# A change to a kernel

A Trainium2 kernel in Tile for eight cores. Each change is traced through the code before it is run; then its result is given, and at the end why.

## The inputs

From the reference program:

~~~python
D_MODEL = 1024
BATCH = 1
SEQ = 256
DEPTH = 2
N_A_LAYERS = DEPTH // 2
N_B_LAYERS = DEPTH - N_A_LAYERS
HEAD_DIM = 64
SB_HEADS = D_MODEL // HEAD_DIM
NSA_HEADS = D_MODEL // HEAD_DIM
NSA_KV_HEADS = 4
NSA_GROUP = NSA_HEADS // NSA_KV_HEADS
N_BRANCHES = 3
ROPE_DIMS = HEAD_DIM // 4
ROPE_THETA = 500000.0
D_FF = -(-8 * D_MODEL // (3 * 256)) * 256
Q_BLOCK = 128
SEL_Q_BLOCK = 64
CMP_BLOCK = 32
CMP_STRIDE = 16
CMP_HIDDEN = 4 * HEAD_DIM
SEL_BLOCK = 64
N_SEL = 8
N_LOCAL_SEL = 2
WINDOW = 512
EPS = 1e-6
NEG = -1e30
FORCE = 1e4
kernel_name = 'hybrid_stickbreak_nsa_yoco'
_drawn_inputs = setup_float32
def setup_float32(seed: int = 0) -> dict:
    key = jax.random.key(0)
    ks = jax.random.split(key, 22)
    f32 = jnp.float32
    def dense(k, shape):
        return jax.random.normal(k, shape, f32) * shape[-2] ** -0.5
    def gain(k, shape):
        return 1.0 + 0.02 * jax.random.normal(k, shape, f32)
    H, G, Dh = NSA_HEADS, NSA_KV_HEADS, HEAD_DIM
    return {
        'x': jax.random.normal(ks[0], (BATCH, SEQ, D_MODEL), f32),
        'ffn1_norm': gain(ks[1], (DEPTH, D_MODEL)),
        'ffn1_w_in': dense(ks[2], (DEPTH, D_MODEL, 2 * D_FF)),
        'ffn1_w_out': dense(ks[3], (DEPTH, D_FF, D_MODEL)),
        'mix_norm': gain(ks[4], (DEPTH, D_MODEL)),
        'ffn2_norm': gain(ks[5], (DEPTH, D_MODEL)),
        'ffn2_w_in': dense(ks[6], (DEPTH, D_MODEL, 2 * D_FF)),
        'ffn2_w_out': dense(ks[7], (DEPTH, D_FF, D_MODEL)),
        'sb_w_qkv': dense(ks[8], (N_A_LAYERS, D_MODEL, 3 * SB_HEADS * Dh)),
        'sb_w_out': dense(ks[9], (N_A_LAYERS, SB_HEADS * Dh, D_MODEL)),
        'kv_norm': gain(ks[10], (D_MODEL,)),
        'nsa_w_kv': dense(ks[11], (D_MODEL, 2 * N_BRANCHES * G * Dh)),
        'nsa_k_norm': gain(ks[12], (N_BRANCHES, Dh)),
        'cmp_pos_k': 0.1 * jax.random.normal(ks[13], (CMP_BLOCK, Dh), f32),
        'cmp_pos_v': 0.1 * jax.random.normal(ks[14], (CMP_BLOCK, Dh), f32),
        'cmp_k_w1': dense(ks[15], (CMP_BLOCK * Dh, CMP_HIDDEN)),
        'cmp_k_w2': dense(ks[16], (CMP_HIDDEN, Dh)),
        'cmp_v_w1': dense(ks[17], (CMP_BLOCK * Dh, CMP_HIDDEN)),
        'cmp_v_w2': dense(ks[18], (CMP_HIDDEN, Dh)),
        'nsa_w_in': dense(ks[19], (N_B_LAYERS, D_MODEL, H * Dh + N_BRANCHES * H)),
        'nsa_q_norm': gain(ks[20], (N_B_LAYERS, Dh)),
        'nsa_w_out': dense(ks[21], (N_B_LAYERS, H * Dh, D_MODEL)),
    }
def setup_float32(seed=0):
    import zlib
    import numpy as np
    out = dict(_drawn_inputs(seed))
    spreads = {}
    factors = {'ffn1_norm': 4.698,
     'mix_norm': 4.026,
     'ffn2_norm': 5.656,
     'kv_norm': 8.0,
     'nsa_k_norm': 8.0,
     'cmp_pos_k': 8.0,
     'cmp_pos_v': 23.049,
     'nsa_q_norm': 8.0}
    for name, (base, spread) in spreads.items():
        noise = np.random.default_rng([zlib.crc32(name.encode()), seed]).standard_normal(out[name].shape)
        drawn = base * np.exp(spread * noise) if base else spread * noise
        out[name] = __import__('jax').numpy.asarray(drawn.astype(out[name].dtype))
    for name, factor in factors.items():
        out[name] = (out[name] * factor).astype(out[name].dtype)
    return out
def setup_inputs():
    return {k: jnp.asarray(v).astype(jnp.bfloat16) for k, v in setup_float32(0).items()}
~~~

## The kernel

This version passes the check below. Parts that the changes do not touch are left out, as marked.

~~~python
import numpy as np
import concourse.bass as bass
from concourse import mybir
F32 = mybir.dt.float32
F16 = mybir.dt.float16
BF = mybir.dt.bfloat16
ALU = mybir.AluOpType
ACTF = mybir.ActivationFunctionType
AX = mybir.AxisListType
EPS = 1e-6
NEG = -1e30
T = 128
# ... lines 13 to 17 left out
def _tables():
    inv = (np.float32(500000.0) ** (-np.arange(0, 16, 2, dtype=np.float32) / np.float32(16))).astype(np.float32)
    p = np.arange(128)
    tab = np.zeros((128, 242), np.float32)
    for i, pos in enumerate((p, p + 128, p * 16 + 31)):
        ang = pos.astype(np.float32)[:, None] * inv[None, :]
        c, s = np.cos(ang), np.sin(ang)
        tab[:, 64 * i:64 * i + 64] = 1.0
        tab[:, 64 * i:64 * i + 16] = np.concatenate([c, c], axis=1)
        tab[:, 192 + 16 * i:208 + 16 * i] = np.concatenate([-s, s], axis=1)
    tab[:, 240] = (p >= 31) * 0.5
    tab[:, 241] = 0.5
    msk = np.zeros((128, 128 * 2 + 32), np.float32)
    t = p[:, None]
    s = p[None, :]
    msk[:, 0:128] = np.where(s >= t, NEG, 0.0)
    msk[:, 128:256] = np.where(s > t, NEG, 0.0)
# ... lines 35 to 41 stand in the diff
        self.make, self.shape, self.dt, self.tile = make, shape, dt, None
        self.users = 0
        self.perm = False
    @property
    def t(self):
        if self.tile is None:
            self.tile = self.make(self.shape, self.dt)
        return self.tile
class _Plan:
    LAT = {"PE": 195, "DVE": 130, "ACT": 140, "POOL": 75, "LINK": 420, "EXT": 0}
    def __init__(self):
        self.ops, self.lastw, self.readers = [], {}, {}
        self.ch = 0
    def op(self, eng, dur, fn, r=(), w=(), lead=0):
        i = len(self.ops)
        bank = lambda k: k[0] if isinstance(k, tuple) and isinstance(k[0], _PT) else k
        r, w = list(dict.fromkeys(map(bank, r))), list(dict.fromkeys(map(bank, w)))
        preds, banks = set(), set()
        for k in r:
            if k in self.lastw:
                preds.add(self.lastw[k])
            rd = self.readers.setdefault(k, [])
            if isinstance(k, _PT):
                preds.update(x for x in rd if self.ops[x]["eng"] != eng)
            rd.append(i)
        for k in w:
            if k in self.lastw:
                preds.add(self.lastw[k])
            preds.update(x for x in self.readers.get(k, ()) if x != i)
            self.lastw[k] = i
            self.readers[k] = []
        for k in tuple(r) + tuple(w):
            if isinstance(k, _PT) and not k.perm:
                banks.add(k)
        for b in banks:
            b.users += 1
        self.ops.append(dict(eng=eng, dur=dur, fn=fn, preds=preds, banks=banks, lead=lead, ch=self.ch, w=[str(x)[-40:] for x in w]))
    def schedule(self, prio, nbanks, window):
# ... lines 80 to 90 left out
        while True:
# ... lines 92 to 117 left out
            for x in succ[i]:
                lat = (0 if eng == "PE" else 65) if ops[x]["eng"] == eng else self.LAT[eng]
# ... lines 120 to 127 left out
    def emit(self, nbanks, filler=None):
# ... lines 129 to 138 left out
        rng = np.random.default_rng(7)
        base = np.array(rank)
        first = np.array([o["ch"] == 0 for o in ops]) * 1.0
# ... lines 142 to 157 left out
        for est, i in order:
            if ops[i]["eng"] == "PE":
# ... lines 160 to 166 left out
def kernel(tc, ins, outs):
# ... lines 168 to 172 left out
    mb = np.concatenate([msk_np, np.eye(128, dtype=np.float32)], axis=1).astype(ml_dtypes.bfloat16)
    msk_d = nc.inline_tensor(mb, name="k_msk")
    id16_d = nc.inline_tensor(np.eye(128).astype(np.float16), name="k_id16")
    G = [list(range(8))]
    from contextlib import ExitStack
    with ExitStack() as es:
        W = es.enter_context(tc.sbuf_pool(name="w", bufs=1))
        R = es.enter_context(tc.sbuf_pool(name="recv", bufs=1))
        PS = es.enter_context(tc.psum_pool(name="ps", bufs=7))
# ... lines 182 to 184 left out
        def mkps(shape, dt):
            return PS.tile(shape, dt, name="ps", tag="ps")
        def ps(shape, dt=F32):
            return _PT(mkps, shape, dt)
        temps = {}
        def tmp(name, shape, dt):
            if name not in temps:
                temps[name] = W.tile(shape, dt, name=name)
            return temps[name]
        def D(n, k=1.04):
            return 70 + k * n
        def A(n, extra=0):
            return 55 + 0.84 * n + extra
        def M(passes, cols):
            return passes * max(30, cols * 0.515)
# ... lines 200 to 248 left out
        id16 = W.tile([128, 128], F16, name="id16")
        idbf = W.tile([128, 128], BF, name="idbf")
        gA_rows = W.tile([8, 128], BF, name="gA_rows")
        gO_rows = W.tile([8, 128], BF, name="gO_rows")
        msk = W.tile([128, 288], BF, name="msk")
# ... lines 254 to 257 left out
        load(act, idbf[:], msk_d[:, 288:416], "idbf", 0)
        load(act, gA_rows[:], ins["ffn1_norm"][0].rearrange("(k p) -> k p", p=128), "gA_rows", 0)
        load(act, id16[:], id16_d[:, :], "id16", 0)
# ... lines 261 to 267 left out
        def load_in(L, name, l):
            if L != "B1":
                wtile(L, "win")
            src = ins[name][l].rearrange("(k p) f -> p k f", p=128)
# ... lines 272 to 275 left out
        def load_out(L, name, l):
            if L != "B1":
                wtile(L, "wout")
            src = ins[name][l]
# ... lines 280 to 309 left out
        for dst, src in ((0, 2), (1, 4), (2, 3), (3, 5), (4, 0), (5, 1)):
# ... lines 311 to 314 left out
        gq = W.tile([128, 1, 64], BF, name="gq")
        small(gq[:], ins["nsa_q_norm"][:, :].partition_broadcast(128), "gq")
        w1, w2 = {}, {}
        posin = W.tile([32, 2, 2, 64], BF, name="posin")
        for i, s in enumerate("kv"):
            w1[s] = W.tile([128, 16, 256], BF, name="w1" + s)
            src = ins[f"cmp_{s}_w1"].rearrange("(j p) f -> p j f", p=128)
            for q in range(4):
                load(sp, w1[s][:, 4 * q:4 * q + 4, :], src[:, 4 * q:4 * q + 4, :], "w1" + s if q == 3 else None, 0.8)
            w2[s] = W.tile([128, 2, 64], BF, name="w2" + s)
# ... lines 325 to 354 left out
        def bcast(dst, src, tsrc, tdst, us, after=None, **kw):
            def go():
                s = next(semit)
                inc = cc.remote_dma_broadcast_einops(dst, src(), remote_sem=s, **kw)
# ... lines 359 to 373 left out
        op("DVE", 100, lambda: dve.tensor_copy(out=idf[:], in_=idbf[:]), r=["idbf"], w=["idf"])
        m2, rcol = {}, {}
        hA0 = [W.tile([128, 8, T], F16, name=f"hA0{c}") for c in range(2)]
        def a0_in(c):
            plan.ch = c
            pt = [ps([128, 4, T], BF), ps([128, 4, T], BF)]
            for q in range(2):
                def tr(q=q):
                    for k in range(4 * q, 4 * q + 4):
                        pe.transpose(pt[q].t[:, k % 4, :], xn_in[:, c, k * 128:(k + 1) * 128], idbf[:])
                op("PE", M(4, 105), tr, r=[f"x{c}", "idbf"], w=[(pt[q], 0)])
            op("DVE", D(512), lambda: dve.tensor_tensor(out=hA0[c][:, 0:4, :], in0=pt[0].t[:], in1=gA[:, 0:4].unsqueeze(2).to_broadcast([128, 4, T]), op=ALU.mult),
               r=[(pt[0], 0), "gA"], w=[("hA0", c, 0)])
            def second():
                for k in range(4):
                    act.activation(out=hA0[c][:, 4 + k, :], in_=pt[1].t[:, k, :], func=ACTF.Copy, scale=gA[:, 4 + k:5 + k])
            if c == 0:
                op("ACT", 4 * A(T, 93), second, r=[(pt[1], 0), "gA"], w=[("hA0", c, 1)])
            else:
                op("DVE", D(512), lambda: dve.tensor_tensor(out=hA0[c][:, 4:8, :], in0=pt[1].t[:], in1=gA[:, 4:8].unsqueeze(2).to_broadcast([128, 4, T]), op=ALU.mult),
                   r=[(pt[1], 0), "gA"], w=[("hA0", c, 1)])
# ... lines 395 to 397 left out
            op("ACT", A(1024, 90), lambda: act.activation(out=junk[:].rearrange("p k t -> p (k t)"), in_=xn_in[:, c, :], func=ACTF.Square, scale=1.0 / 16, accum_out=ms[:]), r=[f"x{c}"], w=[("ms", c)] + [("y", c, q) for q in range(2)])
            op("DVE", D(1), lambda: dve.tensor_scalar(out=m2["A0", c][:], in0=ms[:], scalar1=4 * EPS, scalar2=None, op0=ALU.add), r=[("ms", c)], w=[("m2", "A0", c)])
        def setup2():
            pg2 = ps([128, 8], BF)
            op("PE", 60, lambda: pe.transpose(pg2.t[:], gO_rows[:], idbf[0:8, 0:8]), r=["gO_rows", "idbf"], w=[(pg2, 0)])
            op("ACT", 80, lambda: act.copy(out=gO[:], in_=pg2.t[:]), r=[(pg2, 0)], w=["gO"])
        def stat(L, c):
            if L != "A0":
                m2[L, c] = tmp(f"m2{L}{c}", [128, 1], F32)
                op("DVE", D(8), lambda: dve.reduce_sum(out=m2[L, c][:], in_=ssx[L, c][:, :, 0], axis=AX.X), r=[("ssx", L, c)], w=[("m2", L, c)])
# ... lines 408 to 413 left out
        def ffn_in(L, c):
            plan.ch = c
            src = hA0[c] if L == "A0" else hgx[L, c]
# ... lines 417 to 419 left out
            pa, pb0, pb1 = ps([128, FF]), ps([128, 256]), ps([128, 96])
# ... lines 421 to 423 left out
            def mm(ks, p, o, n):
                for k in ks:
                    pe.matmul(p.t[:], lhsT=src[:, k, :], rhs=win[L][:, k, o:o + n], start=k == 0, stop=k == 7)
            parts = [(0, pa, 0, FF), (1, pb0, FF, 256), (1, pb1, FF + 256, 96)]
            if L == "A0":
                for j in range(2):
                    for q in range(4):
                        for jj, p, o, n in parts:
                            if jj == j:
                                op("PE", M(2, n), lambda q=q, p=p, o=o, n=n: mm((2 * q, 2 * q + 1), p, o, n), r=[("hA0", c, q // 2), ("win", L, j, q)], w=[(p, 0)])
            else:
                for j, p, o, n in parts:
                    op("PE", M(8, n), lambda p=p, o=o, n=n: mm(range(8), p, o, n), r=[("hgx", L, c), ("win", L, j)], w=[(p, 0)])
            op("ACT", A(FF, 93), lambda: act.activation(out=u[:], in_=pa.t[:], func=ACTF.Tanh, scale=rh[:]), r=[(pa, 0), ("rc", L, c)], w=[("th", c)])
            op("DVE", D(FF), lambda: dve.scalar_tensor_tensor(out=u[:], in0=u[:], scalar=1.0, in1=pa.t[:], op0=ALU.add, op1=ALU.mult), r=[("th", c), (pa, 0)], w=[("u", c)])
            pt = [ps([128, 2, T], F16), ps([128, T], F16)]
            for i, (p, o, n) in enumerate(((pb0, 0, 256), (pb1, 256, 96))):
                op("DVE", D(n), lambda p=p, o=o, n=n: dve.scalar_tensor_tensor(out=hd[:, o:o + n], in0=p.t[:], scalar=r2[:], in1=u[:, o:o + n], op0=ALU.mult, op1=ALU.mult),
                   r=[(p, 0), ("u", c), ("r2", c)], w=[("hd", c, i)])
            def tr0():
                for f in range(2):
                    pe.transpose(pt[0].t[:, f, :], hd[:, f * 128:(f + 1) * 128], id16[:])
            op("PE", M(2, T), tr0, r=[("hd", c, 0), "id16"], w=[(pt[0], 0)])
            op("PE", M(1, T), lambda: pe.transpose(pt[1].t[0:96, :], hd[:, 256:FF], id16[:]), r=[("hd", c, 1), "id16"], w=[(pt[1], 0)])
            op("ACT", A(256), lambda: act.copy(out=hdT[:, 0:2, :], in_=pt[0].t[:]), r=[(pt[0], 0)], w=[("hdT", c, 0)])
            op("DVE", D(T), lambda: dve.tensor_copy(out=hdT[0:96, 2, :], in_=pt[1].t[0:96, :]), r=[(pt[1], 0)], w=[("hdT", c, 1)])
            return hdT
        def y_copy(L, c, y, py):
            for q in range(2):
                src = lambda q=q: py[q].t[:]
                if q == 1:
                    op("ACT", A(512), lambda q=q, src=src: names.__setitem__(("y", L, c), act.copy(out=y[:, 4 * q:4 * q + 4, :], in_=src())), r=[(py[q], 0)], w=[("y", c, q)])
                else:
                    op("DVE", D(512), lambda q=q, src=src: dve.tensor_copy(out=y[:, 4 * q:4 * q + 4, :], in_=src()), r=[(py[q], 0)], w=[("y", c, q)])
# ... lines 458 to 463 left out
        def ffn_out(L, c, hd):
            plan.ch = c
            py = [ps([128, 4, T]), ps([128, 4, T])]
            hr = [("hdT", c, f) for f in range(2)] + [("wout", L)]
            if L == "B1":
                for n in range(2):
# ... lines 470 to 473 left out
                    op("PE", M(3, 512), mm, r=hr, w=[(py[n], i) for i in range(4)])
            else:
                for m in range(8):
# ... lines 477 to 480 left out
                    op("PE", M(3, T), mm, r=hr, w=[(py[m // 4], m % 4)])
            y_copy(L, c, tmp(f"y{c}", [128, 8, T], F16), py)
        def proj_out(L, c, w, wt, oT):
            plan.ch = c
            py = [ps([128, 4, T]), ps([128, 4, T])]
            for m in range(8):
                op("PE", M(1, T), lambda m=m: pe.matmul(py[m // 4].t[:, m % 4, :], lhsT=w[:, m * 128:(m + 1) * 128], rhs=oT[:], start=True, stop=True),
                   r=[("oT", c), wt], w=[(py[m // 4], m % 4)])
            y_copy(L, c, tmp(f"y{c}", [128, 8, T], F16), py)
        def upd(L, c):
            plan.ch = c
            N = NEXT[L]
            tg = ("trig", "a2a", L, c)
            pu = ps([128, T]) if N == "F" else hps[c]
            pv = (lambda: pu.t[:]) if N == "F" else (lambda: hv(c))
            if L == "A0":
                op("PE", M(1, T), lambda: pe.matmul(pv(), lhsT=xo_in[:, c, :], rhs=idbf[:], start=c == 0, stop=False, skip_group_check=True), r=["xo", "idbf", tg], w=[(pu, 0)])
            elif N == "F":
                op("PE", M(4, T), lambda: pe.matmul(pv(), lhsT=h[c][:], rhs=idf[:], start=True, stop=False), r=[("h", c), "idf", tg], w=[(pu, 0)])
            def sm():
                for k in range(8):
                    pe.matmul(pv(), lhsT=id16[:], rhs=a2a[L, c][:, k, :], start=False, stop=k == 7, skip_group_check=N != "F")
            op("PE", M(8, T), sm, r=[("a2a", L, c), "id16"], w=[(pu, 0)])
            if N == "F":
                pay = tmp(f"payF{c}", [128, T], BF)
                op("DVE", D(T), lambda: dve.tensor_copy(out=pay[:], in_=pv()), r=[(pu, 0)], w=[("payF", c)])
# ... lines 507 to 510 left out
            op("DVE", D(T), lambda: names.__setitem__(("pay", N, c), dve.tensor_scalar(out=pay[:], in0=pv(), scalar1=gO[:, g:g + 1], scalar2=None, op0=ALU.mult)),
# ... lines 512 to 514 left out
            op("ACT", A(T), lambda: act.activation(out=sq[:], in_=pv(), func=ACTF.Square), r=[(pu, 0)], w=[("sq", c)])
            pss = ps([128, 2])
            if N == "B1":
                op("DVE", D(T), lambda: dve.tensor_copy(out=h[c][:], in_=pv()), r=[(pu, 0)], w=[("h", c)])
            op("PE", 40, lambda: pe.matmul(pss.t[:], lhsT=sq[:], rhs=ones_bf[:, 0:2], start=True, stop=True), r=[("sq", c)], w=[(pss, 0)])
            ss = tmp(f"ss{c}", [128, 1], F32)
            k4 = 4.0 if N in ("B0", "A1", "B1") else 1.0
            op("ACT", A(1), lambda: names.__setitem__(("ss", N, c), act.activation(out=ss[:], in_=pss.t[:, 0:1], func=ACTF.Copy, scale=k4, bias=k4 * EPS / 8)), r=[(pss, 0)], w=[("ss", c)])
            bcast(ssx[N, c][:], lambda: ss[:], ("ss", c), ("ssx", N, c), 20, repeat="R p c -> S p R c")
            if N == "A1":
                pk = tmp(f"pk{c}", [128, T], F16)
                op("ACT", A(T, 93), lambda: act.activation(out=pk[:], in_=pv(), func=ACTF.Copy, scale=gO[:, GI["K"]:GI["K"] + 1]), r=[(pu, 0), "gO"], w=[("pk", c)])
# ... lines 527 to 532 left out
        def sb(c):
            plan.ch = c
            S = (c + 1) * T
            src = hgx["S", c]
            st = [("hgx", "S", c)]
            rc = rstd("S", c)
            pkv, pqq, pkT = ps([128, 256]), ps([128, T]), ps([128, T], F16)
            def mkv():
                for k in range(8):
                    pe.matmul(pkv.t[:], lhsT=src[:, k, :], rhs=wqkv[:, k, 128:384], start=k == 0, stop=k == 7)
            op("PE", M(8, 256), mkv, r=st + [("wqkv", 1), ("wqkv", 2)], w=[(pkv, 0)])
            def mq():
                for k in range(8):
                    pe.matmul(pqq.t[:], lhsT=wqkv[:, k, 0:128], rhs=src[:, k, :], start=k == 0, stop=k == 7)
            op("PE", M(8, T), mq, r=st + [("wqkv", 0)], w=[(pqq, 0)])
            kn = tmp(f"kn{c}", [128, 128], F16)
            op("DVE", D(T), lambda: dve.tensor_scalar(out=kn[:], in0=pkv.t[:, 0:128], scalar1=rc[:], scalar2=None, op0=ALU.mult), r=[(pkv, 0), ("rc", "S", c)], w=[("kn", c)])
            op("PE", M(1, T), lambda: pe.transpose(pkT.t[:], kn[:], id16[:]), r=[("kn", c), "id16"], w=[(pkT, 0)])
            qT = tmp(f"qT{c}", [128, T], F16)
            op("ACT", A(T), lambda: act.mul(out=qT[:], in_=pqq.t[:], mul=0.125), r=[(pqq, 0)], w=[("qT", c)])
            rh = tmp(f"rh{c}", [128, 1], F32)
            op("DVE", D(1), lambda: dve.tensor_scalar(out=rh[:], in0=rc[:], scalar1=0.5, scalar2=None, op0=ALU.mult), r=[("rc", "S", c)], w=[("rh", c)])
            for hh in range(2):
                sl = slice(hh * 64, hh * 64 + 64)
                op("DVE", D(T), lambda hh=hh, sl=sl: dve.tensor_copy(out=skz[sl, hh, c * T:(c + 1) * T], in_=pkT.t[sl, :]),
                   r=[(pkT, 0)], w=[("skz", c, hh)])
            for hh in range(2):
                op("ACT", A(64, 93), lambda hh=hh: act.activation(out=svz[c][:, hh, hh * 64:hh * 64 + 64], in_=pkv.t[:, 128 + hh * 64:192 + hh * 64], func=ACTF.Copy, scale=rc[:]),
# ... lines 561 to 569 left out
            po = ps([128, T])
            for hh in range(2):
                pz = ps([128, S])
                pw = ps([128, c + 1, T], F16)
                def zz(hh=hh, pz=pz):
                    pe.matmul(pz.t[:], lhsT=qT[:], rhs=skz[:, hh, 0:S], start=True, stop=False)
                    pe.matmul(pz.t[:, c * T:S], lhsT=idbf[:], rhs=msk[:, 0:128], start=False, stop=True)
                op("PE", M(1, S + T), zz, r=[("qT", c), "idbf", "msk"] + [("skz", x, hh) for x in range(c + 1)], w=[(pz, 0)])
                op("ACT", A(S, 93), lambda hh=hh, pz=pz: act.activation(out=e[:, hh, :], in_=pz.t[:], func=ACTF.Tanh, scale=rh[:]), r=[(pz, 0), ("rh", c)], w=[("e", c, hh)])
                op("DVE", D(S, .55), lambda hh=hh: dve.tensor_scalar(out=p[:, hh, :], in0=e[:, hh, :], scalar1=-0.5, scalar2=0.5, op0=ALU.mult, op1=ALU.add), r=[("e", c, hh)], w=[("p", c, hh)])
                op("DVE", D(S, 2.1), lambda hh=hh: dve.tensor_tensor_scan(out=sx[:, hh, 0:S][:, ::-1], data0=p[:, hh, :][:, ::-1], data1=p[:, hh, :][:, ::-1], initial=1.0, op0=ALU.mult, op1=ALU.bypass),
                   r=[("p", c, hh)], w=[("sx", c, hh)])
                op("DVE", D(S), lambda hh=hh: dve.tensor_tensor(out=w[:, hh, :], in0=sx[:, hh, 1:S + 1], in1=sx[:, hh, 0:S], op=ALU.subtract), r=[("sx", c, hh)], w=[("w", c, hh)])
                def tr(hh=hh, pw=pw):
                    for b in range(c + 1):
                        pe.transpose(pw.t[:, b, :], w[:, hh, b * T:(b + 1) * T], id16[:])
                op("PE", M(c + 1, T), tr, r=[("w", c, hh), "id16"], w=[(pw, 0)])
                op("ACT", A(S), lambda hh=hh, pw=pw: act.copy(out=wT[:, hh], in_=pw.t[:]), r=[(pw, 0)], w=[("wT", c, hh)])
                def oo(hh=hh):
                    for b in range(c + 1):
                        pe.matmul(po.t[:], lhsT=svz[b][:, hh, :], rhs=wT[:, hh, b, :], start=hh == 0 and b == 0, stop=hh == 1 and b == c)
                op("PE", M(c + 1, T), oo, r=[("wT", c, hh)] + [("svz", x, hh) for x in range(c + 1)], w=[(po, 0)])
            op("ACT", A(T), lambda: act.copy(out=oT[:], in_=po.t[:]), r=[(po, 0)], w=[("oT", c)])
            proj_out("S", c, wsbo, "wsbo", oT)
        rA, rB = {}, {}
        def setup_rope():
            def one(key, P, B, gain, ti, tok):
                rA[key] = W.tile([128, B, 64], F32, name=f"rA{key}")
                rB[key] = W.tile([128, B, 16], F32, name=f"rB{key}")
                cx = tab[0:P, 64 * ti:64 * ti + 64].unsqueeze(1).to_broadcast([P, B, 64])
                op("DVE", D(64 * B), lambda: dve.tensor_tensor(out=rA[key][0:P], in0=gain, in1=cx, op=ALU.mult), r=["tab", tok], w=[("rA", key)])
                for i in range(2):
# ... lines 602 to 644 stand in the diff
        def setup_pos():
            for i, s in enumerate("kv"):
                pp = ps([128, 32], BF)
                op("PE", 40, lambda i=i, pp=pp: pe.transpose(pp.t[:], posin[:, i, :, :].rearrange("p a b -> p (a b)"), idbf[0:32, 0:32]), r=["pos" + s, "idbf"], w=[(pp, 0)])
                x2_write(s, lambda pp=pp: pp.t[:], (pp, 0), 0, 32, "pos")
        def setup_wqg():
            op("DVE", D(48), lambda: dve.tensor_copy(out=wq[:, :, 128:134].rearrange("p k (b h) -> p k b h", b=3),
                                                     in_=wg[:].rearrange("p k (b h) -> p k b h", b=3)[:, :, :, bass.ds(pidv * 2, 2)]), r=["wg"], w=["wqg"])
        def kv(c):
            plan.ch = c
            src = hgx["K", c]
            pk = ps([128, 384])
            def mm():
                for k in range(8):
                    pe.matmul(pk.t[:], lhsT=src[:, k, :], rhs=wkv[:, k, :], start=k == 0, stop=k == 7)
            op("PE", M(8, 384), mm, r=[("hgx", "K", c), "wkv"], w=[(pk, 0)])
            rc = rcol["A1", c]
            rt = ("rc", "A1", c)
            kc = tmp(f"kc{c}", [128, 256], F32)
            op("ACT", A(128), lambda: act.copy(out=kc[:, 0:128], in_=pk.t[:, 0:128]), r=[(pk, 0)], w=[("kc", c, 0)])
            op("ACT", A(128), lambda: act.copy(out=kc[:, 128:256], in_=pk.t[:, 256:384]), r=[(pk, 0)], w=[("kc", c, 1)])
            un, ssq = rope_pre(f"k{c}", ("k", c), 128, 2, lambda: kc[:, 0:128].rearrange("p (b d) -> p b d", b=2), ("kc", c, 0), f"k{c}")
            ak = tmp(f"ak{c}", [128, 2], F32)
            op("DVE", D(2), lambda: dve.scalar_tensor_tensor(out=ssq[:, 1:3], in0=m2["A1", c][:].to_broadcast([128, 2]), scalar=EPS / 4, in1=ssq[:, 1:3], op0=ALU.mult, op1=ALU.add),
               r=[("ssq", ("k", c), 0), ("ssq", ("k", c), 1), ("m2", "A1", c)], w=[("sse", "k", c)])
            op("POOL", 680, lambda: pool_e.tensor_tensor(out=ak[:], in0=ssq[:, 1:3], in1=nhalf[:, 0:2], op=ALU.pow), r=[("sse", "k", c)], w=[("ak", c)])
            op("ACT", A(128, 93), lambda: act.activation(out=nvz[c][:, :, 64:128], in_=pk.t[:, 128:256].rearrange("p (b d) -> p b d", b=2), func=ACTF.Copy, scale=rc[:]), r=[(pk, 0), rt], w=[("nvz", c)])
# ... lines 672 to 689 stand in the diff
            b0 = 0 if c == 0 else 7
            nb = 7 if c == 0 else 8
            nn = b0 + nb
            for s in "kv":
                ph = ps([128, 2, 7, n])
                xt = [("X2", s, i, k) for i in range(2) for k in (("pos", 0) if c == 0 else (0, 1))]
                for m in range(2):
                    def mm(s=s, m=m, ph=ph):
                        for j in range(16):
                            rhs = X2[s][:, st + 2 * j:st + 2 * j + 16 * (n - 1) + 1:16].unsqueeze(1).to_broadcast([128, 7, n])
                            pe.matmul(ph.t[:, m], lhsT=w1[s][:, j, m * 128:(m + 1) * 128], rhs=rhs, start=j == 0, stop=j == 15)
                    op("PE", M(16, 9), mm, r=xt + ["w1" + s], w=[(ph, m)])
                pht = [(ph, 0), (ph, 1)]
                if c == 0:
                    op("DVE", D(2), lambda s=s, ph=ph: dve.tensor_copy(out=cbias[s][:], in_=ph.t[:, :, 0, 0]), r=pht, w=[("cb", s)])
                xh = tmp("xh" + s, [128, 2, 8], F32)
                th = tmp("cth" + s, [128, 2, 8], F32)
                for m in range(2):
                    op("DVE", D(8), lambda s=s, m=m, ph=ph, xh=xh: dve.tensor_scalar(out=xh[:, m, 0:nb], in0=ph.t[:, m, 0, o:o + nb], scalar1=cbias[s][:, m:m + 1], scalar2=0.5, op0=ALU.add, op1=ALU.mult),
                       r=[(ph, m), ("cb", s)], w=[("xh", s, m)])
                op("ACT", A(16), lambda xh=xh, th=th: act.activation(out=th[:, :, 0:nb], in_=xh[:, :, 0:nb], func=ACTF.Tanh), r=[("xh", s, 0), ("xh", s, 1)], w=[("cth", s)])
                op("DVE", D(16), lambda s=s, xh=xh, th=th: dve.scalar_tensor_tensor(out=hcmp[s][:, :, b0:b0 + nb], in0=th[:, :, 0:nb], scalar=1.0, in1=xh[:, :, 0:nb], op0=ALU.add, op1=ALU.mult),
                   r=[("cth", s), ("xh", s, 0), ("xh", s, 1)], w=[("hcmp", s)])
            pcs = [ps([128, 64]), ps([128, 64])]
# ... lines 714 to 720 stand in the diff
            op("ACT", A(64), lambda: act.copy(out=kcc[0:nn, :], in_=pcs[0].t[0:nn, :]), r=[(pcs[0], 0)], w=["kcc"])
            un, ssq = rope_pre("c", "c", nn, 1, lambda: kcc[0:nn, :].unsqueeze(1), "kcc", "c")
# ... lines 723 to 733 stand in the diff
            src = hgx["N", c]
            pq = ps([128, 134])
            def mm():
                for k in range(8):
# ... lines 738 to 804 stand in the diff
                    def tr(hh=hh, b=b, pw=pw):
# ... lines 806 to 812 stand in the diff
                    op("DVE", D(hf * T), lambda hh=hh, pw=pw: dve.tensor_copy(out=wT[:, hh * hf:(hh + 1) * hf, :], in_=pw.t[:]), r=[(pw, 0), (pw, 1)], w=[("nwT", c, hh)])
                else:
                    op("ACT", A(hf * T), lambda hh=hh, pw=pw: act.copy(out=wT[:, hh * hf:(hh + 1) * hf, :], in_=pw.t[:]), r=[(pw, 0), (pw, 1)], w=[("nwT", c, hh)])
                op("ACT", A(T), lambda hh=hh, pwc=pwc: act.copy(out=wTc[:, hh], in_=pwc.t[:]), r=[(pwc, 0)], w=[("nwTc", c, hh)])
                def oo(hh=hh):
                    o = 64 * (1 - hh)
                    n = 0
                    for b in range(2):
                        for k in range(c + 1):
                            pe.matmul(po.t[:], lhsT=nvz[k][:, b, o:o + 128], rhs=wT[:, hh * hf + b * (c + 1) + k, :], start=hh == 0 and n == 0, stop=False)
                            n += 1
                    pe.matmul(po.t[:], lhsT=vcz[c][:, o:o + 128], rhs=wTc[:, hh, :], start=False, stop=hh == 1)
                op("PE", M(hf + 1, T), oo, r=[("nwT", c, hh), ("nwTc", c, hh), ("vcz", c)] + [("nvz", x) for x in range(c + 1)], w=[(po, 0)])
            op("ACT", A(T), lambda: act.copy(out=oT[:], in_=po.t[:]), r=[(po, 0)], w=[("oT", c)])
# ... lines 827 to 834 left out
        for a_ in deferred:
            small(*a_)
# ... lines 837 to 864 left out
        kv(0)
# ... lines 866 to 869 left out
        kv(1)
# ... lines 871 to 886 left out
        warm = PS.tile([128, 256], F32, name="warm", tag="ps")
# ... lines 888 to 890 left out
~~~

## The check

Each version is built for the chip and then run in the instruction-level simulator with its race detector on. The run must end, and the outputs must be finite and agree with the reference within bounds. A version can fail by a data race, a semaphore race, a deadlock, NaN or inf, wrong values, a read of memory that it has not written, or a refusal by the build. The simulator fills memory that was never written with NaN and refuses most reads of bytes that still belong to an earlier tile. Tile gives a tile its slot at its first write; tiles of one tag take their slots in the order in which the code first writes them, while other ready work may be reordered; a deadlock over slots is found when the kernel is built.

## Change 1, to the kernel above

~~~diff
--- before.py
+++ after.py
@@ -35,7 +35,7 @@
     c = np.arange(16)[None, :]
     for k in range(2):
         ok = (16 * c + 31 <= t + 128 * k) & (c < 15)
-        msk[:, 256 + 16 * k:272 + 16 * k] = np.where(ok, 0.0, NEG)
+        msk[:, 256 + 16 * k:272 + 16 * k] = np.where(ok | ~ok.any(axis=1, keepdims=True), 0.0, NEG)
     return tab, msk
 class _PT:
     def __init__(self, make, shape, dt):
@@ -602,43 +602,48 @@
                     sx_ = tab[0:P, 192 + 16 * ti + 8 * i:200 + 16 * ti + 8 * i].unsqueeze(1).to_broadcast([P, B, 8])
                     op("DVE", D(8 * B), lambda i=i, sx_=sx_: dve.tensor_tensor(out=rB[key][0:P, :, 8 * i:8 * i + 8], in0=gain[:, :, 8 - 8 * i:16 - 8 * i], in1=sx_, op=ALU.mult),
                        r=["tab", tok], w=[("rB", key, i)])
+            op("DVE", D(64), lambda: dve.tensor_scalar(out=gq[:], in0=gq[:], scalar1=1.0 / 64, scalar2=None, op0=ALU.mult), r=["gq"], w=["gqs"])
             for c in range(2):
                 one(f"k{c}", 128, 2, gk[:, 1:3, :], c, "gk")
-                one(f"q{c}", 128, 1, gq[:, 0:1, :], c, "gq")
+                one(f"q{c}", 128, 1, gq[:, 0:1, :], c, "gqs")
             one("c", 16, 1, gk[0:16, 0:1, :], 2, "gk")
-        def rope_pre(key, tk, P, B, src, stok, pc_name):
+        def rope_pre(key, tk, P, B, src, stok, pc_name, sqs=0.125, dt=F32):
             ssq = tmp(f"ssq{pc_name}", [128, 3], F32)
             jk = tmp(f"jk{pc_name}", [128, 64], F16)
-            un = tmp(f"un{pc_name}", [128, 2, 64], F32)
+            un = tmp(f"un{pc_name}", [128, 2, 64], dt)
             tt = tmp(f"tt{pc_name}", [128, 2, 16], F32)
             a_, b_ = rA[key], rB[key]
             bb = b_.shape[1]
             def bc(ap, n, B_):
                 return ap if bb == B_ else ap.to_broadcast([P, B_, n])
+            op("DVE", D(64 * B), lambda: dve.tensor_tensor(out=un[0:P, 0:B, :], in0=src(), in1=bc(a_[0:P], 64, B), op=ALU.mult), r=[stok, ("rA", key)], w=[("un", tk)])
+            half = lambda ap: ap.rearrange("p b (i d) -> p b i d", i=2)
+            op("DVE", D(16 * B), lambda: dve.tensor_tensor(out=half(tt[0:P, 0:B, :]), in0=half(src()[:, :, 0:16])[:, :, ::-1, :], in1=half(bc(b_[0:P], 16, B)), op=ALU.mult),
+               r=[stok, ("rB", key, 0), ("rB", key, 1)], w=[("tt", tk, 0)])
+            op("DVE", D(16 * B), lambda: dve.tensor_tensor(out=un[0:P, 0:B, 0:16], in0=un[0:P, 0:B, 0:16], in1=tt[0:P, 0:B, :], op=ALU.add), r=[("tt", tk, 0), ("un", tk)], w=[("un", tk)])
             for b in range(B):
-                op("ACT", A(64, 93), lambda b=b: act.activation(out=jk[0:P, :], in_=src()[:, b, :], func=ACTF.Square, scale=0.125, accum_out=ssq[0:P, 1 + b:2 + b]), r=[stok], w=[("ssq", tk, b)])
-            op("DVE", D(64 * B), lambda: dve.tensor_tensor(out=un[0:P, 0:B, :], in0=src(), in1=bc(a_[0:P], 64, B), op=ALU.mult), r=[stok, ("rA", key)], w=[("un", tk)])
-            for i in range(2):
-                op("DVE", D(8 * B), lambda i=i: dve.tensor_tensor(out=tt[0:P, 0:B, 8 * i:8 * i + 8], in0=src()[:, :, 8 - 8 * i:16 - 8 * i], in1=bc(b_[0:P, :, 8 * i:8 * i + 8], 8, B), op=ALU.mult),
-                   r=[stok, ("rB", key, i)], w=[("tt", tk, i)])
-            op("DVE", D(16 * B), lambda: dve.tensor_tensor(out=un[0:P, 0:B, 0:16], in0=un[0:P, 0:B, 0:16], in1=tt[0:P, 0:B, :], op=ALU.add), r=[("tt", tk, 0), ("tt", tk, 1), ("un", tk)], w=[("un", tk)])
+                op("ACT", A(64, 130), lambda b=b: act.activation(out=jk[0:P, :], in_=src()[:, b, :], func=ACTF.Square, scale=sqs, accum_out=ssq[0:P, 1 + b:2 + b]), r=[stok], w=[("ssq", tk, b)])
             return un, ssq
-        nkz = W.tile([128, 2, 256], F16, name="nkz")
+        nkz = W.tile([128, 2, 2, 256], F16, name="nkz")
         dve.memset(nkz[:], 0.0)
         nvz = [W.tile([128, 2, 192], F16, name=f"nvz{c}") for c in range(2)]
         for c in range(2):
             dve.memset(nvz[c][:], 0.0)
         X2 = {s: W.tile([128, 32 + 256], F16, name="X2" + s) for s in "kv"}
-        hcmp = {s: W.tile([128, 2, 16], F16, name="hcmp" + s) for s in "kv"}
+        hcmp = {s: W.tile([128, 2, 128], F16, name="hcmp" + s) for s in "kv"}
         for s in "kv":
             dve.memset(X2[s][:], 0.0)
             dve.memset(hcmp[s][:], 0.0)
         cbias = {s: W.tile([128, 2], F32, name="cbias" + s) for s in "kv"}
-        kcz = [W.tile([128, 16], F16, name=f"kcz{c}") for c in range(2)]
-        vcz = [W.tile([16, 192], F16, name=f"vcz{c}") for c in range(2)]
+        kcz = [W.tile([128, 2, 16], F16, name=f"kcz{c}") for c in range(2)]
+        vcz = [W.tile([128, 192], F16, name=f"vcz{c}") for c in range(2)]
+        kcr = W.tile([128, 128], F16, name="kcr")
+        dve.memset(kcr[:], 0.0)
+        prcs = [W.tile([128, 2, 128], F16, name=f"nprc{c}") for c in range(2)]
         for c in range(2):
             dve.memset(kcz[c][:], 0.0)
             dve.memset(vcz[c][:], 0.0)
+            dve.memset(prcs[c][:], 0.0)
         def x2_write(s, src, stok, col, n, tok):
             op("ACT", A(n), lambda: act.copy(out=X2[s][0:64, col:col + n], in_=src()[0:64, :]), r=[stok], w=[("X2", s, 0, tok)])
             op("ACT", A(n), lambda: act.copy(out=X2[s][64:128, col - 1 if col else 0:col + n - 1], in_=src()[64:128, (0 if col else 1):]), r=[stok], w=[("X2", s, 1, tok)])
@@ -672,18 +677,20 @@
             cd = tmp(f"cd{c}", [128, 2, 2, 64], F16)
             op("DVE", D(256), lambda: dve.tensor_scalar(out=cd[:], in0=kc[:, 128:256].rearrange("p (b d) -> p b d", b=2).unsqueeze(2).to_broadcast([128, 2, 2, 64]),
                                                         scalar1=rc[:], scalar2=2.0, op0=ALU.mult, op1=ALU.mult), r=[("kc", c, 1), rt], w=[("cd", c)])
-            kr = tmp(f"kr{c}", [128, 2, 64], F16)
+            kr = tmp(f"kr{c}", [128, 2, 2, 64], F16)
             for b in range(2):
-                op("DVE", D(64), lambda b=b: dve.tensor_scalar(out=kr[:, b, :], in0=un[:, b, :], scalar1=ak[:, b:b + 1], scalar2=None, op0=ALU.mult), r=[("un", ("k", c)), ("ak", c)], w=[("kr", c, b)])
-            pt = ps([128, T], F16)
+                op("DVE", D(128), lambda b=b: dve.tensor_scalar(out=kr[:, b], in0=un[:, b:b + 1, :].to_broadcast([128, 2, 64]), scalar1=ak[:, b:b + 1], scalar2=None, op0=ALU.mult), r=[("un", ("k", c)), ("ak", c)], w=[("kr", c, b)])
+            pt = ps([128, 2, T], F16)
             ptc = ps([128, 2, T], F16)
             for i in range(2):
                 op("PE", M(1, T), lambda i=i: pe.transpose(ptc.t[:, i, :], cd[:, i].rearrange("p a d -> p (a d)"), id16[:]), r=[("cd", c), "id16"], w=[(ptc, i)])
-            op("PE", M(1, T), lambda: pe.transpose(pt.t[:], kr[:].rearrange("p b d -> p (b d)"), id16[:]), r=[("kr", c, 0), ("kr", c, 1), "id16"], w=[(pt, 0)])
+            for b in range(2):
+                op("PE", M(1, T), lambda b=b: pe.transpose(pt.t[:, b, :], kr[:, b].rearrange("p a d -> p (a d)"), id16[:]), r=[("kr", c, b), "id16"], w=[(pt, b)])
             for i, s in enumerate("kv"):
                 x2_write(s, lambda i=i: ptc.t[:, i, :], (ptc, i), 32 + c * T, T, c)
-            op("DVE", D(T), lambda: dve.tensor_copy(out=nkz[0:64, 0, c * T:(c + 1) * T], in_=pt.t[0:64, :]), r=[(pt, 0)], w=[("nkz", c, 0)])
-            op("DVE", D(T), lambda: dve.tensor_copy(out=nkz[64:128, 1, c * T:(c + 1) * T], in_=pt.t[64:128, :]), r=[(pt, 0)], w=[("nkz", c, 1)])
+            for hh in range(2):
+                sl = slice(64 * hh, 64 * hh + 64)
+                op("DVE", D(256), lambda hh=hh, sl=sl: dve.tensor_copy(out=nkz[sl, hh, :, c * T:(c + 1) * T], in_=pt.t[sl, :, :]), r=[(pt, 0), (pt, 1)], w=[("nkz", c, hh)])
         def cmp(c):
             plan.ch = c
             st, n, o = (0, 9, 2) if c == 0 else (9 * 16, 8, 0)
@@ -714,7 +721,7 @@
             for i, s in enumerate("kv"):
                 def mm2(i=i, s=s):
                     for m in range(2):
-                        pe.matmul(pcs[i].t[0:nn, :], lhsT=hcmp[s][:, m, 0:nn], rhs=w2[s][:, m, :], start=m == 0, stop=m == 1)
+                        pe.matmul(pcs[i].t[:], lhsT=hcmp[s][:, m, :], rhs=w2[s][:, m, :], start=m == 0, stop=m == 1)
                 op("PE", M(2, 64), mm2, r=[("hcmp", s), "w2" + s], w=[(pcs[i], 0)])
             op("ACT", A(64), lambda: act.copy(out=vcz[c][0:nn, 64:128], in_=pcs[1].t[0:nn, :]), r=[(pcs[1], 0)], w=[("vcz", c)])
             kcc = tmp("kcc", [16, 64], F32)
@@ -723,11 +730,12 @@
             ak = tmp("akc", [128, 1], F32)
             op("DVE", D(1), lambda: dve.tensor_scalar(out=ssq[0:nn, 1:2], in0=ssq[0:nn, 1:2], scalar1=EPS, scalar2=None, op0=ALU.add), r=[("ssq", "c", 0)], w=["ssec"])
             op("POOL", 520, lambda: pool_e.tensor_tensor(out=ak[0:nn], in0=ssq[0:nn, 1:2], in1=nhalf[0:nn, 0:1], op=ALU.pow), r=["ssec"], w=["akc"])
-            kr = tmp("kcr", [16, 64], F16)
-            op("DVE", D(64), lambda: dve.tensor_scalar(out=kr[0:nn, :], in0=un[0:nn, 0, :], scalar1=ak[0:nn, :], scalar2=None, op0=ALU.mult), r=[("un", "c"), "akc"], w=["kcr"])
-            pt = ps([64, 16], F16)
-            op("PE", 40, lambda: pe.transpose(pt.t[:, 0:nn], kr[0:nn, :], id16[0:nn, 0:nn]), r=["kcr", "id16"], w=[(pt, 0)])
-            op("ACT", A(16), lambda: act.copy(out=kcz[c][0:64, 0:nn], in_=pt.t[:, 0:nn]), r=[(pt, 0)], w=[("kcz", c)])
+            kr = kcr
+            op("DVE", D(128), lambda: dve.tensor_scalar(out=kr[0:nn, :].rearrange("p (a d) -> p a d", a=2), in0=un[0:nn, 0:1, :].to_broadcast([nn, 2, 64]), scalar1=ak[0:nn, :], scalar2=None, op0=ALU.mult), r=[("un", "c"), "akc"], w=["kcr"])
+            pt = ps([128, T], F16)
+            op("PE", M(1, T), lambda: pe.transpose(pt.t[:], kr[:], id16[:]), r=["kcr", "id16"], w=[(pt, 0)])
+            for hh in range(2):
+                op("ACT", A(16), lambda sl=slice(64 * hh, 64 * hh + 64), hh=hh: act.copy(out=kcz[c][sl, hh, 0:nn], in_=pt.t[sl, 0:nn]), r=[(pt, 0)], w=[("kcz", c, hh)])
         def nsa(c):
             plan.ch = c
             S = (c + 1) * T
@@ -738,67 +746,58 @@
                     pe.matmul(pq.t[:], lhsT=src[:, k, :], rhs=wq[:, k, :], start=k == 0, stop=k == 7)
             op("PE", M(8, 134), mm, r=[("hgx", "N", c), "wq", "wqg"], w=[(pq, 0)])
             stat("N", c)
-            qf = tmp(f"qf{c}", [128, 134], F32)
-            op("ACT", A(134), lambda: act.copy(out=qf[:], in_=pq.t[:]), r=[(pq, 0)], w=[("qf", c)])
-            un, ssq = rope_pre(f"q{c}", ("q", c), 128, 2, lambda: qf[:, 0:128].rearrange("p (b d) -> p b d", b=2), ("qf", c), f"q{c}")
+            un, ssq = rope_pre(f"q{c}", ("q", c), 128, 2, lambda: pq.t[:, 0:128].rearrange("p (b d) -> p b d", b=2), (pq, 0), f"q{c}", 1.0 / 64, F16)
+            qf = tmp(f"qf{c}", [128, 6], F32)
+            op("ACT", A(6), lambda: act.copy(out=qf[:], in_=pq.t[:, 128:134]), r=[(pq, 0)], w=[("qf", c)])
             ak = tmp(f"aq{c}", [128, 3], F32)
             m_ = m2["N", c]
-            op("DVE", D(2), lambda: dve.scalar_tensor_tensor(out=ssq[:, 1:3], in0=m_[:].to_broadcast([128, 2]), scalar=EPS, in1=ssq[:, 1:3], op0=ALU.mult, op1=ALU.add),
+            op("DVE", D(2), lambda: dve.scalar_tensor_tensor(out=ssq[:, 1:3], in0=m_[:].to_broadcast([128, 2]), scalar=EPS / 64, in1=ssq[:, 1:3], op0=ALU.mult, op1=ALU.add),
                r=[("ssq", ("q", c), 0), ("ssq", ("q", c), 1), ("m2", "N", c)], w=[("sse", "q", c)])
             op("POOL", 680, lambda: pool_e.tensor_tensor(out=ak[:, 1:3], in0=ssq[:, 1:3], in1=nhalf[:, 0:2], op=ALU.pow), r=[("sse", "q", c)], w=[("aq", c)])
             op("POOL", 520, lambda: pool_e.tensor_tensor(out=ak[:, 0:1], in0=m_[:], in1=nhalf[:, 0:1], op=ALU.pow), r=[("m2", "N", c)], w=[("rcN", c)])
             g = tmp(f"gt{c}", [128, 3, 2], F32)
             gl = tmp(f"gl{c}", [128, 6], F32)
-            op("DVE", D(6), lambda: dve.tensor_scalar(out=gl[:], in0=qf[:, 128:134], scalar1=ak[:, 0:1], scalar2=0.5, op0=ALU.mult, op1=ALU.mult), r=[("qf", c), ("rcN", c)], w=[("gl", c)])
+            op("DVE", D(6), lambda: dve.tensor_scalar(out=gl[:], in0=qf[:], scalar1=ak[:, 0:1], scalar2=0.5, op0=ALU.mult, op1=ALU.mult), r=[("qf", c), ("rcN", c)], w=[("gl", c)])
             op("ACT", A(6), lambda: act.activation(out=g[:].rearrange("p b h -> p (b h)"), in_=gl[:], func=ACTF.Tanh), r=[("gl", c)], w=[("g", c)])
             op("DVE", D(2), lambda: dve.tensor_scalar(out=g[:, 0, :], in0=g[:, 0, :], scalar1=1.0, scalar2=tab[:, 240 + c:241 + c], op0=ALU.add, op1=ALU.mult), r=[("g", c), "tab"], w=[("g0", c)])
             op("DVE", D(4), lambda: dve.tensor_scalar(out=g[:, 1:3, :], in0=g[:, 1:3, :], scalar1=1.0, scalar2=None, op0=ALU.add), r=[("g", c)], w=[("g1", c)])
-            qr = tmp(f"qr{c}", [128, 2, 2, 64], F16)
-            qd = tmp(f"qd{c}", [128, 2, T], F16)
-            pt = [ps([128, T], F16), ps([128, T], F16)]
+            qd = tmp(f"qd{c}", [128, T], F16)
+            pt = ps([128, T], F16)
             mx = tmp(f"mx{c}", [128, 2, 3], F32)
             sm = tmp(f"sm{c}", [128, 2, 3], F32)
             pr = tmp(f"att{c}", [128, 4 * S], F16)[:].rearrange("p (h b s) -> p h b s", h=2, b=2)
-            prc = tmp(f"nprc{c}", [128, 2, 16], F16)
+            prc = prcs[c]
             wT = tmp(f"nwT{c}", [128, 4 * (c + 1), T], F16)
-            wTc = tmp(f"nwTc{c}", [16, 2, T], F16)
+            wTc = tmp(f"nwTc{c}", [128, 2, T], F16)
             oT = tmp(f"oT{c}", [128, T], F16)
             po = ps([128, T])
-            for hh in range(2):
-                if hh == 0:
-                    op("DVE", D(128), lambda hh=hh: dve.tensor_scalar(out=qr[:, hh], in0=un[:, hh:hh + 1, :].to_broadcast([128, 2, 64]), scalar1=ak[:, 1 + hh:2 + hh], scalar2=None, op0=ALU.mult), r=[("un", ("q", c)), ("aq", c)], w=[("qr", c, hh)])
-                else:
-                    op("ACT", A(128, 93), lambda hh=hh: act.activation(out=qr[:, hh], in_=un[:, hh:hh + 1, :].to_broadcast([128, 2, 64]), func=ACTF.Copy, scale=ak[:, 1 + hh:2 + hh]), r=[("un", ("q", c)), ("aq", c)], w=[("qr", c, hh)])
-                op("PE", M(1, T), lambda hh=hh: pe.transpose(pt[hh].t[:], qr[:, hh].rearrange("p a d -> p (a d)"), id16[:]), r=[("qr", c, hh), "id16"], w=[(pt[hh], 0)])
-                if hh == 0:
-                    op("DVE", D(T), lambda hh=hh: dve.tensor_copy(out=qd[:, hh], in_=pt[hh].t[:]), r=[(pt[hh], 0)], w=[("qd", c, hh)])
-                else:
-                    op("ACT", A(T), lambda hh=hh: act.copy(out=qd[:, hh], in_=pt[hh].t[:]), r=[(pt[hh], 0)], w=[("qd", c, hh)])
+            op("PE", M(1, T), lambda: pe.transpose(pt.t[:], un[:].rearrange("p b d -> p (b d)"), id16[:]), r=[("un", ("q", c)), "id16"], w=[(pt, 0)])
+            op("DVE", D(T), lambda: dve.tensor_copy(out=qd[:], in_=pt.t[:]), r=[(pt, 0)], w=[("qd", c)])
             pc = ps([128, 2, 16])
             def zc():
                 for hh in range(2):
-                    pe.matmul(pc.t[:, hh, :], lhsT=qd[:, hh, :], rhs=kcz[c][:], start=True, stop=False)
+                    pe.matmul(pc.t[:, hh, :], lhsT=qd[:], rhs=kcz[c][:, hh, :], start=True, stop=False)
                     pe.matmul(pc.t[:, hh, :], lhsT=idbf[:], rhs=msk[:, 256 + 16 * c:272 + 16 * c], start=False, stop=True)
-            op("PE", 140, zc, r=[("qd", c, 0), ("qd", c, 1), "msk", "idbf", ("kcz", c)], w=[(pc, 0)])
+            op("PE", 140, zc, r=[("qd", c), "msk", "idbf", ("kcz", c, 0), ("kcz", c, 1)], w=[(pc, 0)])
             for hh in range(2):
                 z = ps([128, 2, S])
                 def zz(hh=hh, z=z):
-                    pe.matmul(z.t[:], lhsT=qd[:, hh, :], rhs=nkz[:, :, 0:S], start=True, stop=False)
+                    pe.matmul(z.t[:], lhsT=qd[:], rhs=nkz[:, hh, :, 0:S], start=True, stop=False)
                     pe.matmul(z.t[:, :, c * T:S], lhsT=idbf[:], rhs=msk[:, 128:256].unsqueeze(1).to_broadcast([128, 2, 128]), start=False, stop=True)
-                op("PE", M(1, 2 * S + 256), zz, r=[("qd", c, hh), "msk", "idbf"] + [("nkz", x, b) for x in range(c + 1) for b in range(2)], w=[(z, 0)])
+                op("PE", M(1, 2 * S + 256), zz, r=[("qd", c), "msk", "idbf"] + [("nkz", x, hh) for x in range(c + 1)], w=[(z, 0)])
                 op("DVE", D(2 * S), lambda hh=hh, z=z: dve.tensor_reduce(out=mx[:, hh, 1:3], in_=z.t[:], axis=AX.X, op=ALU.max), r=[(z, 0)], w=[("mx", c, hh, 1)])
                 op("DVE", D(16), lambda hh=hh: dve.tensor_reduce(out=mx[:, hh, 0:1], in_=pc.t[:, hh, :], axis=AX.X, op=ALU.max), r=[(pc, hh)], w=[("mx", c, hh, 0)])
-                op("DVE", D(3), lambda hh=hh: dve.tensor_scalar(out=mx[:, hh, :], in0=mx[:, hh, :], scalar1=-0.125, scalar2=None, op0=ALU.mult), r=[("mx", c, hh, 0), ("mx", c, hh, 1)], w=[("nm", c, hh)])
+                op("DVE", D(3), lambda hh=hh: dve.tensor_scalar(out=mx[:, hh, :], in0=mx[:, hh, :], scalar1=ak[:, 1 + hh:2 + hh], scalar2=-1.0, op0=ALU.mult, op1=ALU.mult), r=[("mx", c, hh, 0), ("mx", c, hh, 1), ("aq", c)], w=[("nm", c, hh)])
                 for b in range(2):
-                    op("ACT", A(S, 93), lambda hh=hh, b=b, z=z: act.activation(out=pr[:, hh, b, :], in_=z.t[:, b, :], func=ACTF.Exp, scale=0.125, bias=mx[:, hh, 1 + b:2 + b], accum_out=sm[:, hh, 1 + b:2 + b]),
+                    op("ACT", A(S, 186), lambda hh=hh, b=b, z=z: act.activation(out=pr[:, hh, b, :], in_=z.t[:, b, :], func=ACTF.Exp, scale=ak[:, 1 + hh:2 + hh], bias=mx[:, hh, 1 + b:2 + b], accum_out=sm[:, hh, 1 + b:2 + b]),
                        r=[(z, 0), ("nm", c, hh)], w=[("pr", c, hh, b)])
-                op("ACT", A(16, 93), lambda hh=hh: act.activation(out=prc[:, hh, :], in_=pc.t[:, hh, :], func=ACTF.Exp, scale=0.125, bias=mx[:, hh, 0:1], accum_out=sm[:, hh, 0:1]),
+                op("ACT", A(16, 186), lambda hh=hh: act.activation(out=prc[:, hh, 0:16], in_=pc.t[:, hh, :], func=ACTF.Exp, scale=ak[:, 1 + hh:2 + hh], bias=mx[:, hh, 0:1], accum_out=sm[:, hh, 0:1]),
                    r=[(pc, hh), ("nm", c, hh)], w=[("prc", c, hh)])
                 prt = [("prc", c, hh), ("pr", c, hh, 0), ("pr", c, hh, 1)]
                 op("DVE", D(6), lambda hh=hh: dve.reciprocal(out=sm[:, hh, :], in_=sm[:, hh, :]), r=prt, w=[("sm", c, hh)])
                 op("DVE", D(6), lambda hh=hh: dve.tensor_tensor(out=sm[:, hh, :], in0=sm[:, hh, :], in1=g[:, :, hh], op=ALU.mult), r=[("sm", c, hh), ("g0", c), ("g1", c)], w=[("smg", c, hh)])
                 pw = ps([128, 2 * (c + 1), T], F16)
-                pwc = ps([16, T], F16)
+                pwc = ps([128, T], F16)
                 for b in range(2):
                     op("DVE", D(S, .5), lambda hh=hh, b=b: dve.tensor_scalar(out=pr[:, hh, b, :], in0=pr[:, hh, b, :], scalar1=sm[:, hh, 1 + b:2 + b], scalar2=None, op0=ALU.mult),
                        r=[("smg", c, hh)], w=[("pr", c, hh, b)])
@@ -806,7 +805,7 @@
                         for k in range(c + 1):
                             pe.transpose(pw.t[:, b * (c + 1) + k, :], pr[:, hh, b, k * T:(k + 1) * T], id16[:])
                     op("PE", M(c + 1, T), tr, r=[("pr", c, hh, b), "id16"], w=[(pw, b)])
-                op("DVE", D(16), lambda hh=hh: dve.tensor_scalar(out=prc[:, hh, :], in0=prc[:, hh, :], scalar1=sm[:, hh, 0:1], scalar2=None, op0=ALU.mult), r=[("smg", c, hh)], w=[("prc", c, hh)])
+                op("DVE", D(16), lambda hh=hh: dve.tensor_scalar(out=prc[:, hh, 0:16], in0=prc[:, hh, 0:16], scalar1=sm[:, hh, 0:1], scalar2=None, op0=ALU.mult), r=[("smg", c, hh)], w=[("prc", c, hh)])
                 op("PE", M(1, T), lambda hh=hh, pwc=pwc: pe.transpose(pwc.t[:], prc[:, hh, :], id16[:]), r=[("prc", c, hh), "id16"], w=[(pwc, 0)])
                 hf = 2 * (c + 1)
                 if hh == 0:
~~~

### Trace

1. The hunks in order.
- `_tables`: the compressed-branch mask becomes 0 on rows that have no valid column.
- `setup_rope`: `gq` is scaled in place by 1/64 under the new token `gqs`.
- `rope_pre`: takes `sqs` and `dt`; the two `tt` ops become one with a reversed view; the squares move last.
- Tiles: `nkz` [128,2,2,256], `hcmp` [128,2,128], `kcz` [128,2,16], `vcz` [128,192], new `kcr` and `prcs`, all zeroed by `dve.memset`.
- `kv`: `kr` [128,2,2,64], `pt` [128,2,T], two transposes, `nkz` indexed by head.
- `cmp`: `mm2` runs over all 128 columns; `kcr` is transposed whole; `kcz` is written twice.
- `nsa`: rope reads `pq` in PSUM; `qr` is gone; one transpose gives `qd`; `ak` becomes the Exp scale; `prc`, `wTc` and `pwc` become 128 wide.

2. Mask. `ok` is [128,16]. For k=0, c=0 is valid when t >= 31, so rows 0..30 have none and now hold 0 in all sixteen columns. For k=1 every row has valid columns, and column 15 stays NEG. Do rows 0..30 leak into the output? `tab[:, 240] = (p >= 31) * 0.5` makes `g[:, 0, :]` zero there, so `sm` times `g` is 0 and `prc` becomes 0. The Exp sum is finite, since `kcz[0]` is zero in columns 7..15 and the row maximum contributes about 1. With NEG on a whole row, a scale that is not a power of two would round `bias` differently from the fused product, by a huge amount; the 0 avoids that. On part-masked rows the argument is about -ak*1e30, and Exp gives 0.

3. `gqs`. The DVE op reads `gq` (token of the load) and writes it; `one(f"q{c}", ..., "gqs")` reads token `gqs`, whose last writer is the scaling op. Both q tables come after it, and `rB` uses the same `gain`. Is bf16 times 1/64 exact? It is a power of two, so yes. Double scaling cannot happen, because the op stands outside `for c in range(2)`.

4. Scale algebra. Squares with `scale=1/64` sum to sum(q²)/4096 = mean(q²)/64. With `EPS / 64` the total is (mean + EPS·m)/64, so `ak` = 8·rsqrt(mean + EPS·m). `un` holds q·gain·rope/64. The product `ak*un` is q̂/8, which is 0.125 times the normalised query. The old code had `scale=0.125` on a normalised query, so the logits agree. For k the default `sqs=0.125` goes with the unchanged `EPS / 4`.

5. The reversed view. `half(tt)` is [P,B,2,8]. For i=0 the input is columns 8..15, for i=1 columns 0..7; the old slice `8 - 8*i:16 - 8*i` gives the same. The table half i is `b_[:, :, 8i:8i+8]`, also the same. Is the pattern legal? Partition plus three free dims (b, i, d). The Trainium skill's DVE scalar-operand page gives the tensor-tensor layout three 3-D patterns, and its SBUF page takes the partitions apart from the element steps, so three free dims fit. For q, `bc` broadcasts one table row over two heads with step 0 and then splits the last dim, which is a plain split. A negative step also occurs in the scan of `sb`.

6. PSUM inputs. In `nsa`, `src()` is `pq.t[:, 0:128]`. Each DVE `tensor_tensor` that reads `src()` has `in0` from PSUM and `in1` from SBUF tables; the Trainium skill's PSUM page allows one tensor input from PSUM. The ACT squares and the `qf` copy read the same bank. Can ACT and DVE read that bank at once and collide? `_Plan.op` adds readers on another engine as predecessors for a `_PT` key, and Tile serialises same-bank pairs of two engines. Every such op reads the one tile `pq.t`, so the question closes at Tile's serialising of same-bank pairs of two engines.

7. `un` in F16. Names are `unq0`, `unq1`, `unk0`, `unk1`, `unc`, so no tile is asked for with two dtypes. Does F16 overflow? `un` is roughly q/8 with gains near 8; reaching 65504 would need q near half a million, which a 1024-wide product on a residual of ordinary size does not suggest. The residual's size is not printed as a number. Outside the rope columns 0..15, relative precision matches the old F16 `qr`. The squares still read fp32 `pq`, with `accum_out` into F32 `ssq`.

8. `kv`. `kr[:, b]` is [128,2,64] holding k_b twice. Its transpose puts k_bᵀ in partitions 0..63 and 64..127 of `pt[:, b, :]`. For hh=0 the copy fills `nkz[0:64, 0, :, cT:(c+1)T]`, for hh=1 `nkz[64:128, 1, ...]`; the other halves are zero from the memset. `qd` partitions 64·hh.. hold head hh. So `lhsT=qd[:]`, `rhs=nkz[:, hh, :, 0:S]` sums only that head. At c=1, S=256 gives 2·256 fp32 = 2048 bytes, one bank. Tokens `("nkz", x, hh)` match on both sides, and `(pt, 0), (pt, 1)` cover both transposes.

9. `cmp`. For c=0, `hcmp` columns 0..6 are written and 7..127 are zero; for c=1 columns 7..14 are added and 0..6 stay. `mm2` thus reads only written bytes and fills `pcs[i]` as [128,64]; only 0:nn is read. `vcz` rows nn..127 stay zero. `kcr` rows 0:nn are overwritten (7, then 15) and the rest are zero; the transpose is 128x128 with F16 output. Could the second write overtake the first transpose? The token `kcr` has that transpose as reader, and Tile tracks the tile as well. `kcz[c][sl, hh, 0:nn]` is written for both heads under `("kcz", c, hh)`, and `zc` lists both.

10. Score and softmax path. `zc` for hh=0 completes both matmuls before hh=1 starts in that bank, so the second start clears bits of a finished group only. `nm` reads `("aq", c)`, written by the POOL op on `ak[:, 1:3]`; Exp needs `nm`, so `ak` is ready before its use as scale. A pointer scale and a pointer bias are both accepted by ACTIVATE. `rcN` writes only `ak[:, 0:1]`. `gl` reads `qf[:]`, now exactly the six gate columns.

11. Output path. `prc[:, hh, 0:16]` is written, columns 16..127 are zero from `dve.memset(prcs[c][:], 0.0)`, and the full transpose gives `pwc` [128,T]. `act.copy(out=wTc[:, hh], in_=pwc.t[:])` fits the new [128,2,T]. `vcz[c][:, o:o + 128]` against `wTc[:, hh, :]` has K=128 on both sides, and the padding rows give 0·0. No NaN can enter through unwritten rows.

12. Slots and space. One q transpose bank disappears. Scores can now be computed before `ssx` arrives, which holds `z` and `pc` longer. Can that starve the `pss` bank that sends it? Ops are emitted with bank users counted per `_PT`; the scheduler's body is left out, so no deadlock is shown by a printed line. The send of `ss` precedes that chunk's remote use in every core's identical program. SBUF growth per partition is 3520 bytes against 3072 saved, +448 bytes, which is small.

13. Weighing. Shapes, tokens, zero fills and the scale algebra all close. The riskiest new access is the transpose of the 128-wide `prc` into the K=128 matmul with `vcz`, closed by the memsets of `prcs[c]` and `vcz[c]`. What remains is F16 range in `un` and the unprinted bank scheduler, neither showing a fault. A pass is expected.

Verdict before the run: it passes the check (chance of passing: 87 in 100).

### Result

The version passed the check.

## Why change 1 passed

A near version produced NaN or inf:

~~~text
concourse.bass_interp.WorkerFailure: Worker process crashed during simulation: 1 (exit code 1), 2 (exit code 1), 4 (exit code 1), 5 (exit code 1), 6 (exit code 1), 7 (exit code 1), 8 (exit code 1)
Worker 1 raised bass_rust.NonfiniteError: dt.float32@ps_1504_set:[[32, 128], [1, 16]]_acted has 256 nonfinite elements, 12.5%
(The other workers' errors are in this exception's `raised`, and on stderr.)
~~~

From that version to this one:

~~~diff
--- before.py
+++ after.py
@@ -36,5 +36,5 @@
     for k in range(2):
         ok = (16 * c + 31 <= t + 128 * k) & (c < 15)
-        msk[:, 256 + 16 * k:272 + 16 * k] = np.where(ok, 0.0, NEG)
+        msk[:, 256 + 16 * k:272 + 16 * k] = np.where(ok | ~ok.any(axis=1, keepdims=True), 0.0, NEG)
     return tab, msk
 class _PT:
~~~

The easiest place to break was the compressed-branch Exp on rows 0 to 30 of chunk 0, where no column is valid. `act.activation(out=prc[:, hh, 0:16], ... scale=ak[:, 1 + hh:2 + hh], bias=mx[:, hh, 0:1]` takes a bias that the DVE has already rounded to fp32, while the ScalarE page of the Trainium skill gives scale and bias as one fused multiply-add with a single rounding. With every score at NEG, `ak` times -1e30 plus its rounded negative leaves the rounding error of a number near 1e30, which can be of the order of 1e22. A positive remainder makes Exp infinite. A negative one gives 0, so a zero sum and an infinite reciprocal (not run).

`np.where(ok | ~ok.any(axis=1, keepdims=True), 0.0, NEG)` keeps those scores ordinary, and `tab[:, 240] = (p >= 31) * 0.5` then gates the rows to zero. In the kernel before, `scale=0.125` and the factor `-0.125` were exact powers of two, so the remainder was 0.

The near version differs only in the mask line. Its message names a [128, 16] view with row step 32, the shape of `pc.t[:, hh, :]`. Its 256 bad elements equal 16 whole rows of 16, likely those of the 31 whose remainder was positive; the message does not list the rows.

On a chip. No chip run of this version is shown, and a pass in the simulator leaves that open.

The trace in hindsight. Step 2 decided it: it saw that a whole NEG row under a scale that is not a power of two leaves a huge remainder, and that the new mask line avoids it. The near version's message bears this out. The space sum in step 12 recounts to 3520 - 3072 = 448 bytes. Step 7's F16 range rested on a guess about the residual's size, and step 12's bank question on left-out scheduler lines; the pass settles both for these inputs in the simulator. Step 5 inferred that three free dims fit the instruction; the build accepted the pattern.

To carry over. When a softmax scale changes from a power of two to a per-row value and the bias is the separately rounded negated maximum, check the fully masked rows: with scores near -1e30 the fused product and the bias no longer cancel.
